# A change to a kernel

A Trainium2 kernel in raw Bass. Each change is traced through the code before it is run; then its result is given, and at the end why.

## The inputs

From the reference program:

~~~python
D_MODEL = 1024
BATCH = 1
SEQ = 2048
DEPTH = 1
SSD_HEAD_DIM = 64
SSD_HEADS = D_MODEL // SSD_HEAD_DIM
D_SSD = SSD_HEADS * SSD_HEAD_DIM
SSD_GROUPS = 2
SSD_HEADS_PER_GROUP = SSD_HEADS // SSD_GROUPS
D_STATE = 128
SSD_CONV = 4
SSD_CHUNK = 128
CONV_DIM = D_SSD + 2 * SSD_GROUPS * D_STATE
GM_HEAD_DIM = 128
GM_HEADS = D_MODEL // GM_HEAD_DIM
D_GM = GM_HEADS * GM_HEAD_DIM
GM_CHUNK = 128
D_MIX = D_SSD + D_GM
N_IN = D_SSD + CONV_DIM + SSD_HEADS + 2 * D_GM
D_FF = ((8 * D_MODEL // 3 + 255) // 256) * 256
FF_CONV = 3
N_MOD = 6
EPS = 1e-6
kernel_name = "hybrid_ssd_gmlp_convffn_adaln"
_drawn_inputs = setup_inputs
def setup_inputs(seed: int = 0) -> dict:
    key = jax.random.key(seed)
    ks = jax.random.split(key, 24)
    f32 = jnp.float32
    L = DEPTH
    nrm = lambda k, shape, sc: jax.random.normal(k, shape, f32) * sc
    gain = lambda k, shape: 1.0 + 0.1 * jax.random.normal(k, shape, f32)
    dt0 = jnp.exp(jax.random.uniform(ks[9], (L, SSD_HEADS), f32, math.log(1e-3), math.log(1e-1)))
    return {
        "x": nrm(ks[0], (BATCH, SEQ, D_MODEL), 1.0),
        "c": nrm(ks[1], (BATCH, D_MODEL), 1.0),
        "ada_w": nrm(ks[2], (L, D_MODEL, N_MOD * D_MODEL), 0.5 * D_MODEL ** -0.5),
        "ada_b": nrm(ks[3], (L, N_MOD * D_MODEL), 0.01),
        "norm1_g": gain(ks[4], (L, D_MODEL)),
        "norm2_g": gain(ks[5], (L, D_MODEL)),
        "w_in": nrm(ks[6], (L, D_MODEL, N_IN), D_MODEL ** -0.5),
        "ssd_conv_w": nrm(ks[7], (L, SSD_CONV, CONV_DIM), SSD_CONV ** -0.5),
        "ssd_conv_b": nrm(ks[8], (L, CONV_DIM), 0.01),
        "ssd_dt_bias": dt0 + jnp.log(-jnp.expm1(-dt0)),
        "ssd_a_log": jnp.log(jax.random.uniform(ks[10], (L, SSD_HEADS), f32, 1.0, 16.0)),
        "ssd_d": gain(ks[11], (L, SSD_HEADS)),
        "ssd_norm_g": gain(ks[12], (L, D_SSD)),
        "gm_vnorm_g": gain(ks[13], (L, D_GM)),
        "gm_ws": nrm(ks[14], (L, GM_HEADS, GM_CHUNK, GM_CHUNK), GM_CHUNK ** -0.5),
        "gm_bs": gain(ks[15], (L, GM_HEADS, GM_CHUNK)),
        "gm_out_g": gain(ks[16], (L, D_GM)),
        "w_out": nrm(ks[17], (L, D_MIX, D_MODEL), D_MIX ** -0.5),
        "ff_up": nrm(ks[18], (L, D_MODEL, 2 * D_FF), D_MODEL ** -0.5),
        "ff_conv_w": nrm(ks[19], (L, FF_CONV, D_FF), FF_CONV ** -0.5),
        "ff_conv_b": nrm(ks[20], (L, D_FF), 0.01),
        "ff_down": nrm(ks[21], (L, D_FF, D_MODEL), D_FF ** -0.5),
        "final_g": gain(ks[22], (D_MODEL,)),
    }
def setup_inputs(seed=0):
    import zlib
    import numpy as np
    out = dict(_drawn_inputs(seed))
    spreads = {}
    factors = {'ada_b': 4.204,
     'ssd_conv_b': 8.0,
     'ssd_d': 3.812,
     'ssd_norm_g': 2.809,
     'gm_vnorm_g': 4.716,
     'gm_bs': 3.466,
     'gm_out_g': 2.724,
     'ff_conv_b': 37.749}
    for name, (base, spread) in spreads.items():
        noise = np.random.default_rng([zlib.crc32(name.encode()), seed]).standard_normal(out[name].shape)
        drawn = base * np.exp(spread * noise) if base else spread * noise
        out[name] = __import__('jax').numpy.asarray(drawn.astype(out[name].dtype))
    for name, factor in factors.items():
        out[name] = (out[name] * factor).astype(out[name].dtype)
    return out
~~~

## The kernel

This version passes the check below. Parts that the changes do not touch are left out, as marked.

~~~python
import concourse.bass as bass
from concourse import mybir
from contextlib import ExitStack
def hybrid_decoder_trunk(nc, x, c, ada_w, ada_b, norm1_g, norm2_g, w_in, ssd_conv_w, ssd_conv_b, ssd_dt_bias,
                         ssd_a_log, ssd_d, ssd_norm_g, gm_vnorm_g, gm_ws, gm_bs, gm_out_g, w_out, ff_up,
                         ff_conv_w, ff_conv_b, ff_down, final_g, out):
    F32, F32R, I32 = mybir.dt.float32, mybir.dt.float32r, mybir.dt.int32
    ALU, ACT = mybir.AluOpType, mybir.ActivationFunctionType
    P, W = 128, 512
    _, SEQ, D = x.shape
    BT = W
    NB, NT = SEQ // BT, BT // P
    KD = D // P
    NH = ssd_d.shape[1]
# ... lines 15 to 20 left out
    KF = DFF // P
# ... lines 22 to 25 left out
    XBC, UV, Z, OUT, UP, DOWN = 0, 3 * KD, 7 * KD, 9 * KD, 9 * KD + 4 * KD, 13 * KD + (KF // 2) * KD
    UNITS = DOWN + 2 * KF
    G_UV, G_Z, G_OUT, G_UP, G_DOWN = 3, 7, 9, 11, 11 + KF // 2
    GROUPS = G_DOWN + 2
    S_Z, S_OUT, S_UP, S_DOWN = 3, 5, 7, 7 + KF // 2
    STAGED = 4 * (S_DOWN + 2)
    CONVS = KX + KF
    RING, LEAD, SP_LEAD = 4, 3, 4
    assert UNITS % RING == 0 and XBC % RING == UV % RING == Z % RING == OUT % RING == UP % RING == DOWN % RING == 0
    ctx = ExitStack()
    with ctx:
        place = [nc.sbuf_base + 31 & ~31]
        def fixed(name, shape, dt, at=None):
            n = 4
            for s in shape[1:]:
                n *= s
            if at is None:
                at = place[0]
                place[0] += n + 31 & ~31
            return nc.alloc_sbuf_tensor_at(name, shape, dt, offset=at), at
        w_raw, _ = fixed("w_raw", [P, RING, W], F32)
        w_hi, _ = fixed("w_hi", [P, RING, W], F32R)
        w_lo, _ = fixed("w_lo", [P, RING, W], F32R)
        x2, _ = fixed("x2", [P, NT, D], F32)
        h_hi, h_at = fixed("h_hi", [P, KD, BT], F32R)
        h_lo, _ = fixed("h_lo", [P, KD, BT], F32R)
        region, r_at = fixed("region", [P, 24, 1024], F32)
        KB = 1024
        xT, _ = fixed("xT", [P, KD, BT], F32, r_at)
        bcT, _ = fixed("bcT", [P, 4, BT], F32, r_at + 16 * KB)
        arow, _ = fixed("arow", [P, NH, P], F32, r_at + 24 * KB)
        gmT_hi, _ = fixed("gmT_hi", [P, KD, BT], F32R, r_at)
        gmT_lo, _ = fixed("gmT_lo", [P, KD, BT], F32R, r_at + 16 * KB)
        u_sb, _ = fixed("u_sb", [P, 2, NT, W], F32, r_at + 32 * KB)
        xn2, _ = fixed("xn2", [P, NT, D], F32, r_at + 32 * KB)
        v_sb, _ = fixed("v_sb", [P, 2, NT, W], F32, r_at + 48 * KB)
        yT_hi, _ = fixed("yT_hi", [P, KD, BT], F32R, r_at + 48 * KB)
        yT_lo, _ = fixed("yT_lo", [P, KD, BT], F32R, r_at + 64 * KB)
        xs, _ = fixed("xs", [P, D], F32, r_at + 64 * KB)
        xdt, _ = fixed("xdt", [P, D], F32, r_at + 68 * KB)
        xdec, _ = fixed("xdec", [P, D], F32, r_at + 72 * KB)
        sv_tmp, _ = fixed("sv_tmp", [P, 2, D], F32, r_at + 64 * KB)
        vg_bc, _ = fixed("vg_bc", [P, D], F32, r_at + 72 * KB)
        b_tok, _ = fixed("b_tok", [P, 2, P], F32, r_at + 76 * KB)
        cbm, _ = fixed("cbm", [P, 2, P], F32, r_at + 77 * KB)
        dl, _ = fixed("dl", [P, 2, NH], F32, r_at + 78 * KB)
        dex, _ = fixed("dex", [P, 2, NH], F32, r_at + 78 * KB + 512)
        y_sb, _ = fixed("y_sb", [P, NT, D], F32, r_at + 80 * KB)
        g_hi, _ = fixed("g_hi", [P, KF, BT], F32R, r_at)
        g_lo, _ = fixed("g_lo", [P, KF, BT], F32R, r_at + 2 * KF * KB)
        ADA_RING = 8
        ada_t, _ = fixed("ada_t", [P, ADA_RING, MODS // 2], F32, r_at)
        xn01, xn_at = fixed("xn01", [P, 2, D], F32)
        acsT, _ = fixed("acsT", [NH, BT], F32, xn_at)
        daT, _ = fixed("daT", [NH, BT], F32, xn_at + 2 * KB)
        dt_t, _ = fixed("dt_t", [P, NT, NH], F32, xn_at + 4 * KB)
        dt_b, _ = fixed("dt_b", [P, NT, NH], F32, xn_at + 4 * KB + 256)
        da_t, _ = fixed("da_t", [P, NT, NH], F32, xn_at + 4 * KB + 512)
        acs_t, _ = fixed("acs_t", [P, NT, NH], F32, xn_at + 4 * KB + 768)
        eacs_t, _ = fixed("eacs_t", [P, NT, NH], F32, xn_at + 5 * KB)
        dt_e, _ = fixed("dt_e", [P, NT, NH], F32, xn_at + 5 * KB + 256)
# ... lines 87 to 104 stand in the diff
        R_FW, R_FB, R_BS = 0, 3 * KF, 4 * KF
        ROWS_B = 4 * KF + GH
        col_a, _ = fixed("col_a", [P, ROWS_A], F32)
        col_b, _ = fixed("col_b", [P, ROWS_B], F32)
        NM = MODS // P
        mod_c, _ = fixed("mod_c", [P, NM], F32)
        halo_x, _ = fixed("halo_x", [P, KX, 3], F32)
        halo_f, _ = fixed("halo_f", [P, KF, 2], F32)
        small, _ = fixed("small", [P, 3, NH], F32)
        stats, _ = fixed("stats", [P, 2, 6], F32)
        mv, _ = fixed("mv", [P, 8, 2], F32)
        ms, _ = fixed("ms", [P, 8], F32)
        rt, _ = fixed("rt", [P, 8], F32)
# ... lines 118 to 123 stand in the diff
        rows_m, _ = fixed("rows_m", [P, P], F32, xn_at + KB)
        wdt_raw, _ = fixed("wdt_raw", [P, KD, NH], F32, xn_at + 2 * KB)
        ws_raw, _ = fixed("ws_raw", [P, GH, P], F32, xn_at + 4 * KB)
        mod_row, _ = fixed("mod_row", [1, MODS], F32, h_at)
        def bank(name):
            return ctx.enter_context(nc.psum_tensor(name, [P, W], F32))
        main = [bank(f"main{i}") for i in range(4)]
        pair = [ctx.enter_context(nc.psum_tensor(f"pair{i}", [P, 2, W], F32)) for i in range(2)]
        aux = [pair[i // 2][:, i % 2, :] for i in range(4)]
        mod_d = nc.dram_tensor("mod_scratch", [MODS], F32, kind="Internal").ap()
        acs_d = nc.dram_tensor("acs_scratch", [NB * NT, NH, P], F32, kind="Internal").ap()
        def sem(name):
            return ctx.enter_context(nc.semaphore(name))
        w_in_dma = [sem(f"w_loaded{i}") for i in range(RING)]
        w_hi_ok = sem("w_hi_ok")
        w_lo_ok = sem("w_lo_ok")
        w_used = sem("w_used")
        bank_done = sem("bank_done")
        evacuated = sem("evacuated")
        stage_used = sem("stage_used")
        conv_done = sem("conv_done")
# ... lines 145 to 156 stand in the diff
        t_done = sem("t_done")
        xs_ok = sem("xs_ok")
        cbm_ok = sem("cbm_ok")
        dl_ok, seg_ok, dex_ok, exp_ok = sem("dl_ok"), sem("seg_ok"), sem("dex_ok"), sem("exp_ok")
# ... lines 161 to 168 left out
        const_ok, rows_in, small_in, pro_dma = sem("const_ok"), sem("rows_in"), sem("small_in"), sem("pro_dma")
# ... lines 170 to 174 left out
        wdt_h, wdt_l, a_exp = sem("wdt_h"), sem("wdt_l"), sem("a_exp")
        ready = sem("ready")
        pe_past = sem("pe_past")
# ... lines 178 to 182 left out
        def _(sp):
            cw = ssd_conv_w[0].rearrange("k (j p) -> (k j) p", p=P)
            fw = ff_conv_w[0].rearrange("k (j p) -> (k j) p", p=P)
            for r, n, src in ((R_CONVW, 4 * KX, cw), (R_CONVB, KX, ssd_conv_b[0].rearrange("(j p) -> j p", p=P)),
# ... lines 187 to 191 left out
                sp.dma_start(rows_a[r:r + n, :], src).then_inc(rows_in, 16)
            sp.dma_start(mod_row[0:1, :], ada_b).then_inc(pro_dma, 16)
            for r, n, src in ((R_FW, 3 * KF, fw), (R_FB, KF, ff_conv_b[0].rearrange("(j p) -> j p", p=P)),
                              (R_BS, GH, gm_bs[0])):
                sp.dma_start(rows_b[r:r + n, :], src).then_inc(rows_in, 16)
            for i in range(2 * KD):
                half, k = i // KD, i % KD
                if i >= ADA_RING:
                    sp.wait_ge(ada_used, i - ADA_RING + 1)
                sp.dma_start(ada_t[:, i % ADA_RING, :], ada_w[0, k * P:(k + 1) * P,
                                                              half * (MODS // 2):(half + 1) * (MODS // 2)]
                             ).then_inc(ada_in[i % ADA_RING], 16)
                if i == 0:
                    for s, src in enumerate((ssd_a_log, ssd_d, ssd_dt_bias)):
                        sp.dma_start(small[:, s, :], src.broadcast_to([P, NH])).then_inc(small_in, 16)
# ... lines 207 to 213 stand in the diff
            sp.dma_start(rows_m[0:NM, :], mod_d.rearrange("(j p) -> j p", p=P)).then_inc(mrow_in, 16)
            sp.wait_ge(mod_c_ok, 1)
            sp.wait_ge(ready, 1)
            xv = x[0].rearrange("(b t p) d -> b t p d", t=NT, p=P)
            def load_x(b):
                for t in range(NT):
                    dst = xn01[:, t, :] if t < 2 else xn23[:, t - 2, :]
                    sp.dma_start(dst, xv[bass.ds(b, 1), t, :, :].squeeze(0)).then_inc(x_in, 16)
            load_x(0)
            sp.sem_inc(out_stored, 64)
            def rows(w, k):
                return w[0, k * P:(k + 1) * P, :]
            def load(b, n, src, dst_view=None):
                sp.wait_ge(w_lo_ok, b * UNITS + (n + 1))
                dst = w_raw[:, n % RING, :]
                sp.dma_start(dst if dst_view is None else dst_view(dst), src).then_inc(w_in_dma[n % RING], 16)
# ... lines 230 to 234 left out
            with sp.Fori(0, NB) as b:
                for n in range(SP_LEAD, 3 * KD):
                    xbc_unit(b, n)
                    if n == 12:
                        sp.wait_ge(out_stored, b * 64 + 64)
# ... lines 240 to 243 left out
                for cc in range(NT):
                    for k in range(KD):
                        n = UV + cc * KD + k
                        load(b, n, rows(w_in, k)[:, COL_U + cc * W:COL_U + (cc + 1) * W])
                        if k == 5:
                            if cc == 0:
                                sp.wait_ge(acs_stored, b * 16 + 16)
                            else:
                                sp.wait_ge(yd_done, b * NT + cc)
                            sp.dma_start(arow[:], acs_d[bass.ds(b * NT + cc, 1)].rearrange("o h l -> o (h l)")
                                         .broadcast_to([P, NH * P])).then_inc(arow_in, 16)
                for j in range(2):
                    for k in range(KD):
                        load(b, Z + j * KD + k, rows(w_in, k)[:, j * W:(j + 1) * W])
                        if j == 0 and k == 3:
                            sp.wait_ge(s_done, b * NT + NT)
                            sp.dma_start(vg_bc[:], gm_vnorm_g.broadcast_to([P, D])).then_inc(vg_in, 16)
                for j in range(2):
                    for k in range(2 * KD):
                        kk = (k + KD) % (2 * KD)
                        load(b, OUT + j * 2 * KD + k, rows(w_out, kk)[:, j * W:(j + 1) * W])
                with sp.Fori(0, KF // 2) as j:
                    for k in range(KD):
                        n = UP + k
                        sp.wait_ge(w_lo_ok, b * UNITS + j * KD + (n + 1))
                        src = rows(ff_up, k).rearrange("p (g n) -> p g n", g=2)[:, :, bass.ds(j * (2 * P), 2 * P)]
                        sp.dma_start(w_raw[:, n % RING, :].rearrange("p (g n) -> p g n", g=2), src
                                     ).then_inc(w_in_dma[n % RING], 16)
                nxt = (b + 1) % NB
                for j in range(2):
                    for k in range(KF):
                        load(b, DOWN + j * KF + k, rows(ff_down, k)[:, j * W:(j + 1) * W])
                        if j == 0 and k == 7:
# ... lines 277 to 282 stand in the diff
                    sp.dma_start(w_raw[:, n, :], rows(w_in, n)[:, COL_XBC:COL_XBC + W]).then_inc(w_in_dma[n], 16)
                for t in range(NT):
                    sp.wait_ge(out_ok, b * NT + (t + 1))
                    sp.dma_start(out[0].rearrange("(b t p) d -> b t p d", t=NT, p=P)[bass.ds(b, 1), t, :, :].squeeze(0),
                                 x2[:, t, :]).then_inc(out_stored, 16)
            sp.wait_ge(out_stored, 64 * (NB + 1))
        @block.gpsimd
        def _(pool):
            nc.gpsimd.memset(ident[:], 0.0).then_inc(const_ok, 1)
# ... lines 292 to 297 left out
            pool.sem_inc(w_lo_ok, RING)
            with pool.Fori(0, NB * UNITS // RING) as q:
                for s in range(RING):
                    pool.wait_ge(w_hi_ok, q * RING + (s + 1))
                    pool.wait_ge(w_used, q * RING + (s + 1))
                    nc.gpsimd.tensor_tensor(w_lo[:, s, :], w_raw[:, s, :], w_hi[:, s, :].bitcast(F32),
# ... lines 304 to 312 stand in the diff
            act.sem_inc(silu_done, 2)
            def split(b, n):
                act.wait_ge(w_in_dma[n % RING], slot_full(b, n))
                act.wait_ge(w_used, b * UNITS + (n + 1))
                nc.scalar.activation(w_hi[:, n % RING, :], w_raw[:, n % RING, :], ACT.Copy).then_inc(w_hi_ok, 1)
            def bank_ready(b, G, last, i):
                if i < 3:
# ... lines 320 to 327 stand in the diff
            def silu_tile(b, cv, src, dst):
                act.wait_ge(conv_done, b * CONVS + (cv + 1))
                nc.scalar.activation(dst, src, ACT.Silu).then_inc(silu_done, 1)
            def h_tiles(q, ks, col_scale, col_bias):
                for k in ks:
                    act.wait_ge(h_tr, q * KD + (k + 1))
                    nc.scalar.activation(h_hi[:, k, :], aux[k % 4], ACT.Identity, bias=mod_c[:, col_bias + k:col_bias + k + 1],
                                         scale=mod_c[:, col_scale + k:col_scale + k + 1]).then_inc(h_hi_ok, 1)
# ... lines 336 to 339 left out
            with act.Fori(0, NB) as b:
                at = LEAD
                for j in range(3):
                    for n in range(at, (j + 1) * KD + LEAD):
                        split(b, n)
                        if j == 0 and n == 5:
                            act.wait_ge(dt_biased, b + 1)
                            nc.scalar.activation(dt_e[:], dt_e[:], ACT.Exp, scale=-1.0).then_inc(dt_soft, 1)
# ... lines 348 to 353 left out
                    evac_to_stage(b, j, j, (j + 1) * KD - 1, ACT.Copy)
                    for i in range(4):
                        kx = 4 * j + i
                        silu_tile(b, kx, acc[:, kx % 2, :], xT[:, kx, :] if kx < KD else bcT[:, kx - KD, :])
                        if i in (1, 2):
                            split(b, (j + 1) * KD + LEAD + i - 1)
                    at = (j + 1) * KD + LEAD + 2
                for cc in range(NT):
                    n0, n1 = UV + cc * KD, UV + (cc + 1) * KD
# ... lines 363 to 375 stand in the diff
                            nc.scalar.activation(arow[:], arow[:], ACT.Exp).then_inc(exp_ok, 1)
                    for i in range(4):
                        bank_ready(b, G_UV + cc, n1 - 1, i)
                        dst = (u_sb if cc < 2 else v_sb)[:, cc % 2, i, :]
                        nc.scalar.activation(dst, main[i][:], ACT.Gelu).then_inc(evacuated, 1)
                for j in range(2):
                    for n in range(Z + j * KD + LEAD, Z + (j + 1) * KD + LEAD):
                        split(b, n)
                        if j == 1 and n == OUT + LEAD - 1:
                            for k in range(KD):
                                act.wait_ge(gm_tr, b * KD + (k + 1))
                                nc.scalar.activation(gmT_hi[:, k, :], aux[k % 4], ACT.Copy,
                                                     scale=col_a[:, R_GO + k:R_GO + k + 1]).then_inc(gm_hi_ok, 1)
# ... lines 389 to 402 stand in the diff
                        n = UP + LEAD + m
                        act.wait_ge(w_in_dma[n % RING], b * (16 * UNITS // RING) + j * (16 * KD // RING) + 16 * (n // RING + 1))
                        act.wait_ge(w_used, b * UNITS + j * KD + (n + 1))
                        nc.scalar.activation(w_hi[:, n % RING, :], w_raw[:, n % RING, :], ACT.Copy).then_inc(w_hi_ok, 1)
                    for i in range(4):
                        if i < 3:
                            act.wait_ge(bank_done, b * (3 * GROUPS) + j * 3 + (3 * G_UP + i + 1))
                        else:
                            act.wait_ge(w_used, b * UNITS + j * KD + (UP + KD + RING))
                        act.wait_ge(stage_used, b * STAGED + j * 4 + (4 * S_UP + i + 1))
                        nc.scalar.activation(stage[:, i, HALO:], main[i][:], ACT.Copy).then_inc(evacuated, 1)
# ... lines 414 to 416 left out
                for j in range(2):
                    n0 = DOWN + j * KF
# ... lines 419 to 426 left out
        def _(dve):
            steps = [0]
            def link(ins):
                steps[0] += 1
                ins.then_inc(dve_step, 1)
                dve.wait_ge(dve_step, steps[0])
            def fresh():
                dve.sem_clear(dve_step)
                steps[0] = 0
            V = nc.vector
            def rms_stats(i, parts):
                for s, part in enumerate(parts):
# ... lines 439 to 459 stand in the diff
                    link(V.tensor_scalar(acc[:, k % 2, :], aux[k % 4], mod_c[:, col_scale + k:col_scale + k + 1],
                                         mod_c[:, col_bias + k:col_bias + k + 1], ALU.mult, ALU.add))
                    V.tensor_tensor(h_lo[:, k, :], acc[:, k % 2, :], h_hi[:, k, :].bitcast(F32),
                                    ALU.subtract).then_inc(h_lo_ok, 1)
            def norm_x(p):
                tiles = [xn01[:, 0, :], xn01[:, 1, :], xn23[:, 0, :], xn23[:, 1, :]]
                dve.wait_ge(x_in, p * (16 * NT) + 16 * NT)
                for t in range(NT):
                    rms_stats(t, [tiles[t][:, 0:W], tiles[t][:, W:D]])
                rms_rstd(NT)
                for t in range(NT):
                    V.tensor_scalar(tiles[t], tiles[t], rstd[:, t:t + 1], None, ALU.mult).then_inc(xn_ok, 1)
# ... lines 472 to 474 left out
            link(V.memset(rt[:], 0.0))
            dve.wait_ge(col_tr, 2)
            V.tensor_copy(col_a[:], aux[0][:, 0:ROWS_A]).then_inc(col_ok, 1)
            V.tensor_copy(col_b[:], aux[0][:, P:P + ROWS_B]).then_inc(col_ok, 1)
            for g in range(2):
                dve.wait_ge(ws_tr, g + 1)
# ... lines 481 to 487 stand in the diff
            for half in range(2):
                for m in range(6):
                    if m == 0:
                        dve.wait_ge(ada_done, half + 1)
                    src = (main + aux)[m][0:1, :]
                    dst = mod_row[0:1, (6 * half + m) * W:(6 * half + m + 1) * W]
                    V.tensor_tensor(dst, src, dst, ALU.add).then_inc(mod_ok, 1)
            dve.wait_ge(mrow_tr, 1)
            link(V.tensor_copy(mod_c[:], aux[0][:, 0:NM]))
            V.scalar_tensor_tensor(out=mod_c[:, KD:2 * KD], in0=mod_c[:, KD:2 * KD], scalar=1.0,
                                   in1=col_a[:, R_N1:R_N1 + KD], op0=ALU.add, op1=ALU.mult)
            V.scalar_tensor_tensor(out=mod_c[:, 4 * KD:5 * KD], in0=mod_c[:, 4 * KD:5 * KD], scalar=1.0,
                                   in1=col_a[:, R_N2:R_N2 + KD], op0=ALU.add, op1=ALU.mult).then_inc(mod_c_ok, 1)
            dve.wait_ge(mod_c_ok, 1)
            V.tensor_copy(rt[:, 0:1], rt[:, 0:1]).then_inc(ready, 1)
            dve.wait_ge(ready, 1)
            norm_x(0)
            h_lows(0, range(KD), KD, 0)
            dve.sem_inc(stage_used, 4)
# ... lines 507 to 512 stand in the diff
                                       ).then_inc(dt_biased, 1)
                dve.wait_ge(dt_soft, b + 1)
                link(V.tensor_scalar(dt_s[:], dt_e[:], 2.0, None, ALU.add))
                link(V.reciprocal(dt_s[:], dt_s[:]))
                link(V.tensor_tensor(dt_s[:], dt_s[:], dt_e[:], ALU.mult))
                link(V.tensor_tensor(dt_q[:], dt_s[:], dt_s[:], ALU.mult))
                link(V.tensor_scalar(dt_p[:], dt_q[:], 1.0 / 19.0, None, ALU.mult))
# ... lines 520 to 527 left out
                V.tensor_tensor(da_t[:], dt_t[:], small[:, 0, :].unsqueeze(1).broadcast_to([P, NT, NH]),
                                ALU.mult).then_inc(da_ok, 1)
# ... lines 530 to 537 left out
                def conv(cv, i, taps, halo, wcol, bcol, a):
                    K = taps
# ... lines 540 to 542 left out
                    for tap in range(K - 1):
                        lo = HALO - (K - 1) + tap
                        ins = V.scalar_tensor_tensor(out=acc[:, a, :], in0=stage[:, i, lo:lo + W], scalar=wcol(tap),
# ... lines 546 to 548 left out
                        else:
                            ins.then_inc(conv_done, 1)
                def full(G, i):
                    dve.wait_ge(evacuated, b * (4 * GROUPS) + (4 * G + i + 5))
                for j in range(3):
                    for i in range(4):
# ... lines 555 to 559 left out
                        V.tensor_copy(halo_x[:, kx, :], stage[:, i, W:]).then_inc(stage_used, 1)
# ... lines 561 to 566 left out
                for cc in range(NT):
# ... lines 568 to 578 left out
                    V.tensor_tensor(cbm[:], aux[2][:, 2 * P:4 * P].rearrange("p (g n) -> p g n", g=2),
                                    tri[:].unsqueeze(1).broadcast_to([P, 2, P]), ALU.mult).then_inc(cbm_ok, 1)
# ... lines 581 to 583 left out
                    V.tensor_tensor(heads(xdec[:]), heads(xdt[:]), dex[:, 0, :].unsqueeze(2)
                                    .broadcast_to([P, NH, HD]), ALU.mult).then_inc(xdec_ok, 1)
# ... lines 586 to 593 left out
                    for g in range(2):
                        hs = slice(g * NH // 2, (g + 1) * NH // 2)
                        last = V.tensor_tensor(arow[:, hs, :], arow[:, hs, :], cbm[:, g, :].unsqueeze(1)
# ... lines 597 to 608 left out
                    V.tensor_tensor(y_sb[:, cc, :], y_sb[:, cc, :], pair[1][:].rearrange("p g n -> p (g n)"),
                                    ALU.add).then_inc(yd_used, 1)
# ... lines 611 to 618 left out
                for t in range(NT):
                    dve.wait_ge(sv_done, b * NT + (t + 1))
                    V.tensor_tensor(sv_tmp[:, t % 2, :], pair[t % 2][:].rearrange("p g n -> p (g n)"), vg_bc[:],
                                    ALU.mult).then_inc(sv_used, 1)
                    dve.wait_ge(sv_used, b * NT + (t + 1))
                    for h in range(GH):
                        uu = u_sb[:, h // 4, t, (h % 4) * P:(h % 4 + 1) * P]
                        last = V.scalar_tensor_tensor(out=uu, in0=sv_tmp[:, t % 2, h * P:(h + 1) * P],
# ... lines 627 to 634 left out
                def gate_y(j):
                    for t in range(NT):
                        full(G_Z + j, t)
                        yy = y_sb[:, t, j * W:(j + 1) * W]
                        V.tensor_tensor(yy, yy, stage[:, t, HALO:], ALU.mult).then_inc(stage_used, 1)
# ... lines 640 to 647 left out
                dve.wait_ge(stage_used, b * STAGED + (4 * (S_Z + 2) + 4))
# ... lines 649 to 651 left out
                rms_rstd(8)
                for t in range(NT):
                    for j in range(2):
                        yy = y_sb[:, t, j * W:(j + 1) * W]
                        last = V.tensor_scalar(yy, yy, rstd[:, j * NT + t:j * NT + t + 1], None, ALU.mult)
                    last.then_inc(y_ok, 1)
                for k in range(KD):
                    dve.wait_ge(y_hi_ok, b * KD + (k + 1))
# ... lines 660 to 679 stand in the diff
                    fresh()
                    for i in range(2):
                        m = j * 2 + i
                        dve.wait_ge(evacuated, b * (4 * GROUPS) + j * 4 + (4 * G_UP + i + 5))
# ... lines 684 to 686 left out
                        V.tensor_copy(halo_f[:, bass.ds(m, 1), :].squeeze(1), stage[:, i, W + 1:]).then_inc(stage_used, 1)
                    for i in range(2):
# ... lines 689 to 692 left out
                        link(V.tensor_tensor(val, val, acc[:, i, :], ALU.mult))
                        link(V.tensor_copy(g_hi[:, bass.ds(m, 1), :].squeeze(1), val))
                        V.tensor_tensor(g_lo[:, bass.ds(m, 1), :].squeeze(1), val,
                                        g_hi[:, bass.ds(m, 1), :].squeeze(1).bitcast(F32), ALU.subtract
                                        ).then_inc(stage_used, 1)
# ... lines 698 to 704 stand in the diff
                for t in range(NT):
                    rms_stats(t, [x2[:, t, 0:W], x2[:, t, W:D]])
                rms_rstd(NT)
                for t in range(NT):
                    V.scalar_tensor_tensor(out=x2[:, t, :], in0=x2[:, t, :], scalar=rstd[:, t:t + 1], in1=fg_bc[:],
                                           op0=ALU.mult, op1=ALU.mult).then_inc(out_ok, 1)
        @block.tensor
        def _(pe):
            T = nc.tensor
            pe.wait_ge(const_ok, 4)
# ... lines 715 to 721 stand in the diff
                    last.then_inc(ws_tr, 1)
            pe.wait_ge(cact_ok, 1)
            pe.wait_ge(col_ok, 2)
            pe.wait_ge(ws_ok, 2)
            banks = main + aux
# ... lines 727 to 737 left out
            T.transpose(aux[0][:, 0:NM], rows_m[0:NM, :], ident[0:NM, 0:NM]).then_inc(mrow_tr, 1)
            def h_transpose(q, ks, tiles):
                for k in ks:
                    if k >= 4:
                        pe.wait_ge(h_lo_ok, q * KD + (k - 3))
# ... lines 743 to 747 left out
            pe.wait_ge(xn_ok, NT)
            h_transpose(0, range(KD), xn)
            pe.wait_ge(h_lo_ok, KD)
            pe.sem_inc(w_used, RING)
            def unit(n_at, n, G_at, first, last, mms):
                pe.wait_ge(w_lo_ok, n_at)
                for i in range(4):
                    if first:
                        pe.wait_ge(evacuated, G_at + (i + 1))
                    for p, (a, w) in enumerate(mms(i)):
                        ins = T.matmul(main[i][:], a, w, start=first and p == 0, stop=last and p == 2)
                    if last and i < 3:
                        ins.then_inc(bank_done, 1)
                ins.then_inc(w_used, 1)
            def tokens_out(hi, lo, k, s):
                return lambda i: ((hi[:, k, i * P:(i + 1) * P], w_hi[:, s, :]), (hi[:, k, i * P:(i + 1) * P], w_lo[:, s, :]),
                                  (lo[:, k, i * P:(i + 1) * P], w_hi[:, s, :]))
            def channels_out(k, s):
                return lambda i: ((w_hi[:, s, i * P:(i + 1) * P], h_hi[:, k, :]), (w_hi[:, s, i * P:(i + 1) * P], h_lo[:, k, :]),
                                  (w_lo[:, s, i * P:(i + 1) * P], h_hi[:, k, :]))
            with pe.Fori(0, NB) as b:
                def run(n, G, k, K, mms):
                    unit(b * UNITS + (n + 1 + RING), n, b * (4 * GROUPS) + 4 * G, k == 0, k == K - 1, mms)
                for j in range(3):
# ... lines 772 to 784 stand in the diff
                                last = T.transpose(aux[3][0:NH, t * P:(t + 1) * P], da_t[:, t, :], ident[:])
                            last.then_inc(da_tr, 1)
                        if j == 1 and k == 1:
                            pe.wait_ge(acs_ok, b + 1)
                            pe.sem_inc(pe_past, 1)
                            for t in range(NT):
                                last = T.transpose(aux[3][:, t * NH:(t + 1) * NH], acsT[:, t * P:(t + 1) * P],
                                                   ident[0:NH, 0:NH])
                            last.then_inc(acs_tr, 1)
                def chunk_scores(cc):
                    ts = slice(cc * P, (cc + 1) * P)
# ... lines 796 to 823 left out
                def chunk_ydiag(cc):
                    pe.wait_ge(att_ok, b * NT + (cc + 1))
                    pe.wait_ge(yoff_used, b * NT + (cc + 1))
                    for h in range(NH):
                        o = (h % (NH // 2)) * HD
                        last = T.matmul(aux[2 + h // (NH // 2)][:, o:o + HD], arow[:, h, :], xdt[:, h * HD:(h + 1) * HD],
                                        start=True, stop=True)
                    last.then_inc(yd_done, 1)
                for cc in range(NT):
                    for k in range(KD):
# ... lines 834 to 840 stand in the diff
                        if k == 7:
                            chunk_state(cc)
                def spatial(t):
                    pe.wait_ge(v_ok, b * NT + (t + 1))
# ... lines 845 to 872 left out
                for j in range(2):
                    for k in range(KD):
# ... lines 875 to 881 left out
                            spatial(2)
                        if j == 1 and k == 1:
                            spatial(3)
                        if j == 1 and k == 6:
# ... lines 886 to 909 stand in the diff
                    for k in range(KF):
                        if j == 0:
                            if k == 0:
                                pe.wait_ge(stage_used, b * STAGED + (4 * S_DOWN))
                            if k >= KF - 2:
# ... lines 915 to 921 stand in the diff
                pe.wait_ge(h_lo_ok, b * (2 * KD) + 3 * KD)
_INS = ['x', 'c', 'ada_w', 'ada_b', 'norm1_g', 'norm2_g', 'w_in', 'ssd_conv_w', 'ssd_conv_b', 'ssd_dt_bias',
        'ssd_a_log', 'ssd_d', 'ssd_norm_g', 'gm_vnorm_g', 'gm_ws', 'gm_bs', 'gm_out_g', 'w_out', 'ff_up',
        'ff_conv_w', 'ff_conv_b', 'ff_down', 'final_g']
# ... lines 926 to 940 left out
~~~

## The check

Each version is built for the chip and then run in the instruction-level simulator with its race detector on. The run must end, and the outputs must be finite and agree with the reference within bounds. A version can fail by a data race, a semaphore race, a deadlock, NaN or inf, wrong values, a read of memory that it has not written, or a refusal by the build. The simulator fills memory that was never written with NaN and refuses most reads of bytes that still belong to an earlier tile. The race detector takes semaphore waits and drains, with what follows from them, as order. Queue order serves between TensorE's matmuls and transposes, except in the row-tile case below; on another engine it does not order a compute instruction's write after an earlier compute instruction's read, whatever the distance. It also counts as data races, when nothing orders them, two engines on one PSUM bank and 32-partition quadrant, reads included; two matmuls from different row tiles of one tiling mode into one bank and quadrant; and two Pool instructions in which different Q7 cores both read or both write the same 16 partitions, the cores being counted from each operand's start partition. A wait on an engine's compute instruction covers its earlier compute instructions. Most reads of SBUF or PSUM bytes last written under another tensor's name are refused, padding included.

## Change 1, to the kernel above

~~~diff
--- before.py
+++ after.py
@@ -87,18 +87,18 @@
         dt_s, _ = fixed("dt_s", [P, NT, NH], F32, xn_at + 5 * KB + 512)
         dt_q, _ = fixed("dt_q", [P, NT, NH], F32, xn_at + 5 * KB + 768)
         dt_p, _ = fixed("dt_p", [P, NT, NH], F32, xn_at + 7 * KB)
+        stats2, _ = fixed("stats2", [P, NT, 2, 6], F32, xn_at + 7 * KB + 256)
         HALO, SW = 3, W + 3
         stage, s_at = fixed("stage", [P, 4, SW], F32)
         xn23, _ = fixed("xn23", [P, 2, D], F32, s_at)
         acc, _ = fixed("acc", [P, 2, W], F32)
         g_bc, _ = fixed("g_bc", [P, D], F32)
-        fg_bc, _ = fixed("fg_bc", [P, D], F32)
+        fg_bc, _ = fixed("fg_bc", [P, D], F32, r_at + 92 * KB)
         state, _ = fixed("state", [P, D], F32)
         wsT, _ = fixed("wsT", [P, GH, P], F32)
         ident, _ = fixed("ident", [P, P], F32)
         tri, _ = fixed("tri", [P, P], F32)
-        wdt_hi, _ = fixed("wdt_hi", [P, KD, NH], F32R)
-        wdt_lo, _ = fixed("wdt_lo", [P, KD, NH], F32R)
+        wdt, _ = fixed("wdt", [P, 2 * KD * NH + P - NH], F32R)
         R_CONVW, R_CONVB = 0, 4 * KX
         R_SN, R_GO, R_N1, R_N2, R_C = 5 * KX, 5 * KX + KD, 5 * KX + 2 * KD, 5 * KX + 3 * KD, 5 * KX + 4 * KD
         ROWS_A = 5 * KX + 5 * KD
@@ -118,6 +118,7 @@
         rstd, _ = fixed("rstd", [P, 8], F32)
         c_act, _ = fixed("c_act", [P, KD], F32)
         zeros, _ = fixed("zeros", [NH, P], F32, xn_at + 6 * KB)
+        print(nc.sbuf_usable_end-place[0])
         assert place[0] <= nc.sbuf_usable_end, (place[0], nc.sbuf_usable_end)
         rows_a, _ = fixed("rows_a", [P, P], F32, xn_at)
         rows_b, _ = fixed("rows_b", [P, P], F32, xn_at + 512)
@@ -145,12 +146,13 @@
         silu_done = sem("silu_done")
         x_in = sem("x_in")
         xn_ok = sem("xn_ok")
+        rstd_ok, xn_act_ok = sem("rstd_ok"), sem("xn_act_ok")
         h_tr = sem("h_tr")
         h_hi_ok, h_lo_ok = sem("h_hi_ok"), sem("h_lo_ok")
         x2_in = sem("x2_in")
         g2_in = sem("g2_in")
         vg_in = sem("vg_in")
-        dt_mm, dt_biased, dt_soft = sem("dt_mm"), sem("dt_biased"), sem("dt_soft")
+        dt_mm, dtT_ok, dt_tr, dt_biased, dt_soft = (sem(n) for n in ("dt_mm", "dtT_ok", "dt_tr", "dt_biased", "dt_soft"))
         da_ok, da_tr, acs_ok, acs_tr = sem("da_ok"), sem("da_tr"), sem("acs_ok"), sem("acs_tr")
         acs_t_ok, eacs_ok, acs_stored = sem("acs_t_ok"), sem("eacs_ok"), sem("acs_stored")
         arow_in = sem("arow_in")
@@ -207,7 +209,6 @@
                     sp.dma_start(ws_raw[:], gm_ws[0].rearrange("h t s -> t h s")).then_inc(small_in, 16)
                     sp.dma_start(wdt_raw[:], w_in[0, :, COL_DT:COL_U].rearrange("(k p) n -> p k n", p=P)
                                  ).then_inc(small_in, 16)
-                    sp.dma_start(fg_bc[:], final_g.unsqueeze(0).broadcast_to([P, D])).then_inc(small_in, 16)
             sp.wait_ge(mod_ok, 12)
             sp.dma_start(mod_d.unsqueeze(0), mod_row[0:1, :]).then_inc(mod_stored, 16)
             sp.wait_ge(mod_stored, 16)
@@ -277,6 +278,7 @@
                             sp.wait_ge(stage_used, b * STAGED + (4 * S_DOWN + 4))
                             sp.dma_start(g_bc[:], mod_d[5 * D:6 * D].unsqueeze(0).broadcast_to([P, D])
                                          ).then_inc(g2_in, 16)
+                            sp.dma_start(fg_bc[:], final_g.unsqueeze(0).broadcast_to([P, D])).then_inc(g2_in, 16)
                             load_x(nxt)
                 for n in range(SP_LEAD):
                     sp.wait_ge(w_lo_ok, b * UNITS + (UNITS + n + 1))
@@ -304,9 +306,9 @@
                                             ALU.subtract).then_inc(w_lo_ok, 1)
         @block.scalar
         def _(act):
-            act.wait_ge(small_in, 96)
+            act.wait_ge(small_in, 80)
             nc.scalar.activation(small[:, 0, :], small[:, 0, :], ACT.Exp).then_inc(a_exp, 1)
-            nc.scalar.activation(wdt_hi[:], wdt_raw[:], ACT.Copy).then_inc(wdt_h, 1)
+            nc.scalar.activation(wdt[:, 0:KD * NH].rearrange("p (k n) -> p k n", k=KD), wdt_raw[:], ACT.Copy).then_inc(wdt_h, 1)
             act.wait_ge(col_ok, 2)
             nc.scalar.activation(c_act[:], col_a[:, R_C:R_C + KD], ACT.Silu).then_inc(cact_ok, 1)
             act.sem_inc(evacuated, 4)
@@ -320,8 +322,8 @@
                     act.wait_ge(bank_done, b * (3 * GROUPS) + (3 * G + i + 1))
                 else:
                     act.wait_ge(w_used, b * UNITS + (last + 1 + RING))
-            def evac_to_stage(b, G, S, last, func):
-                for i in range(4):
+            def evac_to_stage(b, G, S, last, func, banks=range(4)):
+                for i in banks:
                     bank_ready(b, G, last, i)
                     act.wait_ge(stage_used, b * STAGED + (4 * S + i + 1))
                     nc.scalar.activation(stage[:, i, HALO:], main[i][:], func).then_inc(evacuated, 1)
@@ -363,13 +365,13 @@
                     at = max(at, n0 + LEAD)
                     for n in range(at, n1 + LEAD):
                         split(b, n)
-                        if n == n0 + 7:
+                        if n == n0 + (8 if cc == 0 else 7):
                             act.wait_ge(t_done, b * NT + (cc + 1))
                             for h in range(2):
                                 nc.scalar.activation(xs[:, h * W:(h + 1) * W], aux[h], ACT.Copy).then_inc(xs_ok, 1)
                             nc.scalar.activation(b_tok[:], aux[2][:, 0:2 * P].rearrange("p (g n) -> p g n", g=2),
                                                  ACT.Copy).then_inc(xs_ok, 1)
-                        if n == n0 + 8:
+                        if n == n0 + (9 if cc == 0 else 8):
                             act.wait_ge(dl_ok, b * NT + (cc + 1))
                             nc.scalar.activation(dex[:], dl[:], ACT.Exp).then_inc(dex_ok, 1)
                             act.wait_ge(seg_ok, b * NT + (cc + 1))
@@ -389,14 +391,24 @@
                     evac_to_stage(b, G_Z + j, S_Z + j, Z + (j + 1) * KD - 1, ACT.Silu)
                 for j in range(2):
                     n0 = OUT + 2 * j * KD
-                    for n in range(n0 + LEAD, n0 + 2 * KD + LEAD):
+                    for n in range(n0 + LEAD, n0 + 2 * KD + (0 if j else LEAD)):
                         split(b, n)
                         if j == 0 and n in (n0 + LEAD + 6, n0 + LEAD + 7):
                             for k in range(4) if n == n0 + LEAD + 6 else range(4, KD):
                                 act.wait_ge(y_tr, b * KD + (k + 1))
                                 nc.scalar.activation(yT_hi[:, k, :], aux[k % 4], ACT.Copy,
                                                      scale=col_a[:, R_SN + k:R_SN + k + 1]).then_inc(y_hi_ok, 1)
-                    evac_to_stage(b, G_OUT + j, S_OUT + j, n0 + 2 * KD - 1, ACT.Copy)
+                    if j == 0:
+                        evac_to_stage(b, G_OUT, S_OUT, n0 + 2 * KD - 1, ACT.Copy)
+                evac_to_stage(b, G_OUT + 1, S_OUT + 1, UP - 1, ACT.Copy, range(3))
+                split(b, UP)
+                split(b, UP + 1)
+                evac_to_stage(b, G_OUT + 1, S_OUT + 1, UP - 1, ACT.Copy, (3,))
+                split(b, UP + 2)
+                act.wait_ge(rstd_ok, b + 1)
+                for t in (2, 3):
+                    nc.scalar.activation(xn2[:, t, :], x2[:, t, :], ACT.Copy, scale=rstd[:, t:t + 1]
+                                         ).then_inc(xn_act_ok, 1)
                 h_tiles(b * 2 + 1, range(KD), 4 * KD, 3 * KD)
                 with act.Fori(0, KF // 2) as j:
                     for m in range(KD):
@@ -439,21 +451,24 @@
                     last = V.bn_stats(stats[:, s, :], part)
                 link(last)
                 link(V.bn_aggr(mv[:, i, :], stats[:, 0:len(parts), :]))
-            def rms_rstd(n):
-                link(V.tensor_copy(rt[:, 0:n], mv[:, 0:n, 0]))
-                link(V.tensor_tensor(ms[:, 0:n], rt[:, 0:n], rt[:, 0:n], ALU.mult))
+            def rms_rstd(n, done=None):
+                link(V.tensor_tensor(ms[:, 0:n], mv[:, 0:n, 0], mv[:, 0:n, 0], ALU.mult))
                 link(V.scalar_tensor_tensor(out=ms[:, 0:n], in0=ms[:, 0:n], scalar=EPS, in1=mv[:, 0:n, 1],
                                             op0=ALU.add, op1=ALU.add))
                 link(V.tensor_scalar(rt[:, 0:n].bitcast(I32), ms[:, 0:n].bitcast(I32), 1, None,
                                      ALU.arith_shift_right))
                 link(V.tensor_scalar(rstd[:, 0:n].bitcast(I32), rt[:, 0:n].bitcast(I32), -1.0, float(0x5F3759DF),
                                      ALU.mult, ALU.add))
-                for _ in range(3):
+                for it in range(3):
                     link(V.tensor_tensor(rt[:, 0:n], rstd[:, 0:n], rstd[:, 0:n], ALU.mult))
                     link(V.scalar_tensor_tensor(out=rt[:, 0:n], in0=rt[:, 0:n], scalar=-0.5, in1=ms[:, 0:n],
                                                 op0=ALU.mult, op1=ALU.mult))
-                    link(V.scalar_tensor_tensor(out=rstd[:, 0:n], in0=rt[:, 0:n], scalar=1.5, in1=rstd[:, 0:n],
-                                                op0=ALU.add, op1=ALU.mult))
+                    ins = V.scalar_tensor_tensor(out=rstd[:, 0:n], in0=rt[:, 0:n], scalar=1.5, in1=rstd[:, 0:n],
+                                                 op0=ALU.add, op1=ALU.mult)
+                    if it == 2 and done is not None:
+                        ins.then_inc(done, 1)
+                    else:
+                        link(ins)
             def h_lows(q, ks, col_scale, col_bias):
                 for k in ks:
                     dve.wait_ge(h_hi_ok, q * KD + (k + 1))
@@ -481,7 +496,9 @@
                 V.tensor_tensor(wsT[:, 4 * g:4 * g + 4, :], aux[2 + g].rearrange("p (h n) -> p h n", h=4),
                                 tri[:].unsqueeze(1).broadcast_to([P, 4, P]), ALU.mult).then_inc(ws_ok, 1)
             dve.wait_ge(wdt_h, 1)
-            link(V.tensor_tensor(wdt_lo[:], wdt_raw[:], wdt_hi[:].bitcast(F32), ALU.subtract))
+            V.memset(wdt[:, 2 * KD * NH:].bitcast(F32), 0.0)
+            link(V.tensor_tensor(wdt[:, KD * NH:2 * KD * NH].rearrange("p (k n) -> p k n", k=KD), wdt_raw[:],
+                                 wdt[:, 0:KD * NH].rearrange("p (k n) -> p k n", k=KD).bitcast(F32), ALU.subtract))
             dve.wait_ge(a_exp, 1)
             link(V.tensor_scalar(small[:, 0, :], small[:, 0, :], -1.0, None, ALU.mult))
             dve.wait_ge(pro_dma, 16)
@@ -507,6 +524,8 @@
             with dve.Fori(0, NB) as b:
                 fresh()
                 dve.wait_ge(dt_mm, b + 1)
+                V.tensor_copy(daT[:], aux[3][0:NH, :]).then_inc(dtT_ok, 1)
+                dve.wait_ge(dt_tr, b + 1)
                 link(V.tensor_tensor(dt_b[:], aux[3][:, 0:NT * NH].rearrange("p (t h) -> p t h", h=NH),
                                      small[:, 2, :].unsqueeze(1).broadcast_to([P, NT, NH]), ALU.add))
                 V.scalar_tensor_tensor(out=dt_e[:], in0=dt_b[:], scalar=-1.0, in1=dt_b[:], op0=ALU.mult, op1=ALU.max
@@ -660,20 +679,25 @@
                     V.scalar_tensor_tensor(out=yT_lo[:, k, :], in0=aux[k % 4], scalar=col_a[:, R_SN + k:R_SN + k + 1],
                                            in1=yT_hi[:, k, :].bitcast(F32), op0=ALU.mult, op1=ALU.subtract
                                            ).then_inc(y_lo_ok, 1)
-                def residual(G, j):
-                    for t in range(NT):
+                def residual(G, j, tiles=range(NT)):
+                    for t in tiles:
                         full(G, t)
                         link(V.tensor_tensor(stage[:, t, HALO:], stage[:, t, HALO:], g_bc[:, j * W:(j + 1) * W], ALU.mult))
                         V.tensor_tensor(x2[:, t, j * W:(j + 1) * W], x2[:, t, j * W:(j + 1) * W], stage[:, t, HALO:],
                                         ALU.add).then_inc(stage_used, 1)
                 dve.wait_ge(x2_in, b * 32 + 32)
                 residual(G_OUT, 0)
-                residual(G_OUT + 1, 1)
-                dve.wait_ge(stage_used, b * STAGED + (4 * (S_OUT + 2) + 4))
-                for t in range(NT):
-                    rms_stats(t, [x2[:, t, 0:W], x2[:, t, W:D]])
-                rms_rstd(NT)
-                for t in range(NT):
+                dve.wait_ge(stage_used, b * STAGED + (4 * (S_OUT + 1) + 4))
+                for t in range(NT):
+                    V.bn_stats(stats2[:, t, 0, :], x2[:, t, 0:W])
+                for t in range(NT):
+                    residual(G_OUT + 1, 1, (t,))
+                    dve.wait_ge(stage_used, b * STAGED + (4 * (S_OUT + 1) + t + 5))
+                    link(V.bn_stats(stats2[:, t, 1, :], x2[:, t, W:D]))
+                    link(V.bn_aggr(mv[:, t, :], stats2[:, t, :, :]))
+                rms_rstd(NT, rstd_ok)
+                dve.wait_ge(rstd_ok, b + 1)
+                for t in range(2):
                     V.tensor_scalar(xn2[:, t, :], x2[:, t, :], rstd[:, t:t + 1], None, ALU.mult).then_inc(xn_ok, 1)
                 h_lows(b * 2 + 1, range(KD), 4 * KD, 3 * KD)
                 with dve.Fori(0, KF // 2) as j:
@@ -698,7 +722,7 @@
                 fresh()
                 norm_x(b + 1)
                 h_lows(b * 2 + 2, range(KD), KD, 0)
-                dve.wait_ge(g2_in, b * 16 + 16)
+                dve.wait_ge(g2_in, b * 32 + 32)
                 residual(G_DOWN, 0)
                 residual(G_DOWN + 1, 1)
                 dve.wait_ge(stage_used, b * STAGED + (4 * (S_DOWN + 2) + 4))
@@ -715,7 +739,7 @@
             pe.wait_ge(rows_in, 160)
             T.transpose(aux[0][:, 0:ROWS_A], rows_a[0:ROWS_A, :], ident[0:ROWS_A, 0:ROWS_A]).then_inc(col_tr, 1)
             T.transpose(aux[0][:, P:P + ROWS_B], rows_b[0:ROWS_B, :], ident[0:ROWS_B, 0:ROWS_B]).then_inc(col_tr, 1)
-            pe.wait_ge(small_in, 96)
+            pe.wait_ge(small_in, 80)
             for h in range(GH):
                 last = T.transpose(aux[2 + h // 4][:, (h % 4) * P:(h % 4 + 1) * P], ws_raw[:, h, :], ident[:])
                 if h % 4 == 3:
@@ -772,13 +796,19 @@
                     for k in range(KD):
                         run(j * KD + k, j, k, KD, channels_out(k, k % RING))
                         if j == 0 and k == 1:
+                            for kk in range(KD):
+                                for p, (w, a) in enumerate(((0, h_hi), (0, h_lo), (1, h_hi))):
+                                    last = T.matmul(aux[3], wdt[:, (w * KD + kk) * NH:(w * KD + kk) * NH + P],
+                                                    a[:, kk, :], start=kk == 0 and p == 0,
+                                                    stop=kk == KD - 1 and p == 2)
+                            last.then_inc(dt_mm, 1)
+                        if j == 0 and k == 2:
+                            pe.wait_ge(dtT_ok, b + 1)
+                            pe.sem_inc(pe_past, 1)
                             for t in range(NT):
-                                ts = slice(t * P, (t + 1) * P)
-                                for kk in range(KD):
-                                    for p, (a, w) in enumerate(((h_hi, wdt_hi), (h_hi, wdt_lo), (h_lo, wdt_hi))):
-                                        last = T.matmul(aux[3][:, t * NH:(t + 1) * NH], a[:, kk, ts], w[:, kk, :],
-                                                        start=kk == 0 and p == 0, stop=kk == KD - 1 and p == 2)
-                            last.then_inc(dt_mm, 1)
+                                last = T.transpose(aux[3][:, t * NH:(t + 1) * NH], daT[:, t * P:(t + 1) * P],
+                                                   ident[0:NH, 0:NH])
+                            last.then_inc(dt_tr, 1)
                         if j == 0 and k == 5:
                             pe.wait_ge(da_ok, b + 1)
                             for t in range(NT):
@@ -834,7 +864,7 @@
                         run(UV + cc * KD + k, G_UV + cc, k, KD, tokens_out(h_hi, h_lo, k, k % RING))
                         if k == 1 and cc:
                             chunk_ydiag(cc - 1)
-                        if k == 3:
+                        if k == (4 if cc == 0 else 3):
                             chunk_scores(cc)
                         if k == 5:
                             chunk_yoff(cc)
@@ -886,24 +916,35 @@
                             gm_transpose(range(4))
                         if j == 1 and k == 7:
                             gm_transpose(range(4, KD))
+                def out_ops(k):
+                    ops = (gmT_hi, gmT_lo) if k < KD else (yT_hi, yT_lo)
+                    return tokens_out(*ops, k % KD, k % RING)
                 for j in range(2):
-                    for k in range(2 * KD):
+                    for k in range(2 * KD - (RING if j else 0)):
                         if j == 0 and k < KD:
                             pe.wait_ge(gm_lo_ok, b * KD + (k + 1))
                         if j == 0 and k >= KD:
                             pe.wait_ge(y_lo_ok, b * KD + (k - KD + 1))
-                        ops = (gmT_hi, gmT_lo) if k < KD else (yT_hi, yT_lo)
-                        run(OUT + j * 2 * KD + k, G_OUT + j, k, 2 * KD, tokens_out(*ops, k % KD, k % RING))
+                        run(OUT + j * 2 * KD + k, G_OUT + j, k, 2 * KD, out_ops(k))
                         if j == 0 and k == 6:
                             y_transpose(range(4))
                         if j == 0 and k == 7:
                             y_transpose(range(4, KD))
-                pe.wait_ge(xn_ok, b * (2 * NT) + 2 * NT)
+                pe.wait_ge(w_lo_ok, b * UNITS + (UP + RING))
+                for i in range(4):
+                    for k in range(2 * KD - RING, 2 * KD):
+                        for p, (a, w) in enumerate(out_ops(k)(i)):
+                            ins = T.matmul(main[i][:], a, w, start=False, stop=k == 2 * KD - 1 and p == 2)
+                        if i == 3:
+                            ins.then_inc(w_used, 1)
+                        elif k == 2 * KD - 1:
+                            ins.then_inc(bank_done, 1)
+                pe.wait_ge(xn_ok, b * (NT + 2) + 2)
+                pe.wait_ge(xn_act_ok, b * 2 + 2)
                 h_transpose(b * 2 + 1, range(KD), [xn2[:, t, :] for t in range(NT)])
-                pe.wait_ge(h_lo_ok, b * (2 * KD) + 2 * KD)
-                pe.sem_inc(pe_past, 1)
                 with pe.Fori(0, KF // 2) as j:
                     for k in range(KD):
+                        pe.wait_ge(h_lo_ok, b * (2 * KD) + (KD + k + 1))
                         unit(b * UNITS + j * KD + (UP + k + 1 + RING), UP + k, b * (4 * GROUPS) + j * 4 + 4 * G_UP,
                              k == 0, k == KD - 1, channels_out(k, k % RING))
                 for j in range(2):
@@ -915,7 +956,7 @@
                                 pe.wait_ge(stage_used, b * STAGED + (4 * S_DOWN + 4 - (KF - 1 - k)))
                         run(DOWN + j * KF + k, G_DOWN + j, k, KF, tokens_out(g_hi, g_lo, k, (j * KF + k) % RING))
                         if j == 0 and k == 13:
-                            pe.wait_ge(xn_ok, b * (2 * NT) + 3 * NT)
+                            pe.wait_ge(xn_ok, b * (NT + 2) + (NT + 2 + NT))
                             h_transpose(b * 2 + 2, range(4), xn)
                         if j == 0 and k == 16:
                             h_transpose(b * 2 + 2, range(4, KD), xn)
~~~

### Trace

**1. Hunks in order.**
- Buffers: `stats2` added at `xn_at + 7 KB + 256`; `fg_bc` moved to `r_at + 92 KB`; `wdt` replaces `wdt_hi`/`wdt_lo`; a `print` is added.
- Semaphores: `rstd_ok`, `xn_act_ok`, `dtT_ok`, `dt_tr`.
- `fg_bc` DMA moves from the prologue (`small_in` 96 to 80) to the DOWN phase under `g2_in`.
- ACT: `evac_to_stage` takes `banks`; cc = 0 triggers move one unit later; the second OUT half ends in split evacuation; ACT writes `xn2` tiles 2 and 3 on `xn_act_ok`.
- DVE: `rms_rstd` drops a copy and takes `done`; pad memset; `daT` copy; residual is mixed with statistics; only two `xn2` tiles stay on DVE; `g2_in` wait 32 per trip.
- PE: dt matmul is transposed into `aux[3]`, then transposed back; last four OUT units are reordered by bank; `xn_ok` thresholds change; `h_lo_ok` is waited on per k in UP.

**2. Space and overlays.** KD = 8, NH = 16, NT = 4, KF = 22. `wdt` takes 368*4 = 1472 bytes against 1024 before, while `fg_bc` gives back 4096, so the total shrinks. `stats2` is 4*2*6*4 = 192 bytes at 7 KB + 256 to 7 KB + 448. `dt_p` ends at 7 KB + 256, `zeros` at 6 KB + 512, and `xn01` at 8 KB, so nothing live collides. `fg_bc` occupies 92 to 96 KB of a 96 KB region. `g_lo` ends at 88 KB; `y_sb` tile 3 is its only neighbour of that time. The SP DMA follows `sp.wait_ge(stage_used, b * STAGED + (4 * S_DOWN + 4))`, later than every UP step, and `y_sb` was transposed long before that.

**3. DMA counts.** Three `small` loads, `ws_raw` and `wdt_raw` make 5*16 = 80, matching both printed waits. `g2_in` receives 32 per trip and DVE waits for `b * 32 + 32`, the full sum. The Trainium skill's DMA page says only a full count means the data has landed; the full sum needs all increments of both DMAs. The next trip's DMAs follow DVE progress past that wait.

**4. The new dt product.** The highest slice starts at 15*16 = 240 and ends at 368, exactly the tensor's width. Columns 0:128 are written by ACT, 128:256 by the subtraction and 256:368 by the memset, all under `wdt`. The `link` on the subtraction also covers the memset ahead of it. Output `aux[3]` is 128 x 512 fp32, one bank. `start` comes once at kk = 0, p = 0 and the group is closed before other use. DVE copies rows 0:16 to `daT` and raises `dtT_ok`; PE waits for b + 1, transposes into `aux[3]`, and DVE waits on `dt_tr`. Bank access is therefore in turn. Can ACT deadlock at n == 5 on `dt_biased`? PE reaches k == 2 with units 0 to 5 already split, so `dt_tr` arrives. That loop advances.

**5. cc = 0 shift.** `chunk_scores(0)` follows unit k = 4. ACT's split of n0 + 8 needs the slot of n0 + 4, which that unit frees first; `t_done` then comes directly afterwards. n0 + 9 is within the range ending at n0 + 10. The bodies of `chunk_scores` and the DVE part are left out.

**6. `rms_rstd` and residual.** The square reads `mv[:, 0:n, 0]` after a linked `bn_aggr`. The last instruction carries `rstd_ok`, and both DVE and ACT wait for b + 1. In the loop over t, DVE waits for `4 * (S_OUT + 1) + t + 5`: the initial 4, plus 4*(S_OUT + 1) through the first OUT half, plus t + 1, which is the exact count. The first-half `bn_stats` finish before the linked second-half ones.

**7. Reordered OUT tail.** PE waits for `w_lo_ok` UP + 4 = initial 4 plus all units up to UP - 1. Banks 0, 1 and 2 complete with `bank_done`, then bank 3 raises `w_used` once per k. ACT evacuates 0 to 2, then `split(b, UP)` needs `w_used` UP + 1, which the first k of bank 3 gives; UP + 1 needs UP + 2; bank 3 needs UP + 4, given by the fourth. No cycle arises. The `stop=False` group stays open across units with `start=False`, one group per bank.

**8. `xn_ok` counted by hand.** `norm_x(0)` raises `xn_ok` to 4 before the loop. In trip b the loop `for t in range(2)` gives 2, then `norm_x(b + 1)` gives 4, so a trip adds 6.
- Trip 0: starts at 4, is 6 after `xn2`, 10 after `norm_x`.
- Trip 1: starts at 10, 12 after `xn2`, 16 at the end.
- Trip 3: starts at 22, 24 after `xn2`.

PE's wait before the second transpose is `pe.wait_ge(xn_ok, b * (NT + 2) + 2)`: 2, 8, 14, 20 for b = 0 to 3. The values needed are 6, 12, 18, 24. It is short by NT, the prologue's four. The old form `b * (2 * NT) + 2 * NT` gave 8 at b = 0, which did include them. The later wait `b * (NT + 2) + (NT + 2 + NT)` gives 10 at b = 0, which is right. So the first wait passes at once on every trip.

**9. Does another line order tiles 0 and 1?** PE also has `pe.wait_ge(xn_act_ok, b * 2 + 2)`. ACT raises it after `act.wait_ge(rstd_ok, b + 1)` and its own writes of tiles 2 and 3. ACT waits on nothing DVE does after `rstd_ok`. DVE's writes `V.tensor_scalar(xn2[:, t, :], ...)` for t = 0 and 1 come after `rstd_ok`, carrying only `xn_ok`. `h_transpose` waits on `h_lo_ok` only for k >= 4; for k = 0 to 3 its printed head has no wait, and the transposes read all four tiles of `xn2`. Lines 743 to 747 are left out, but they serve three calls with different `q`, and the `xn_ok` waits stand outside at each call. `h_lo_ok` for k >= 4 is itself a result of those first transposes. PE's reads of `xn2[:, 0, :]` and `xn2[:, 1, :]` are thus not ordered after DVE's writes.

**10. Which symptom appears?** DVE's two fp32 tile writes are likely shorter than ACT's two activations: about 0.83 ns per element on ACT against a doubled DVE rate. So the bytes are probably in place by then, and stale data under the name `u_sb` is less likely. Between two engines the detector accepts only waits and drains, with what follows from them, as order, and none exists here, so the pair is reported regardless of timing.

**11. Remaining places.** The UP wait `b * (2 * KD) + (KD + k + 1)` matches: h_lo_ok is 8 + 16b before, 16 + 16b after. `rstd` is rewritten by `norm_x` only after the h tiles have passed through PE and ACT. ACT's `xn2` writes over `u_sb` follow `rstd_ok`, later than the gm transposes.

**12. Weighing.** One fault stands: the `xn_ok` threshold lacks the prologue's 4, leaving DVE writes and PE reads of `xn2` tiles 0 and 1 unordered in the first trip. It holds on every schedule. The forecast is a data race.

Verdict before the run: it fails with a data race (chance of passing: 4 in 100).

### Result

The version failed with a data race.

~~~text
RaceCondition: Single-core race (core 0)
READ(xn2_62) without proper synchronization with prior op WRITE(xn2_62) which is DVE instruction #484, but this READ is only synchronized with DVE instructions through #483.
Prior Instruction I-3513 : DVE TensorScalarPtr wait:S[rstd_ok]>=R[DVE_tmp_2637] out=[dt.float32@xn2_62_set:[[4096, 128], [1, 1024]]] in=[dt.float32@x2_52_set:[[4096, 128], [1, 1024]], dt.float32@rstd_112_set:[[8, 128], [1, 1]]] op0=AluOpType.mult reverse0=False op1=AluOpType.bypass reverse1=False apply_transpose=False is_tensor_scalar_addr=False is_scalar_tensor_tensor=False is_tensor_tensor_scan=False negate_second_output=False  update:S[xn_ok]++1
Current Instruction I-6175 :  PE Matmult wait:S[xn_act_ok]>=R[PE_tmp_6172] out=[dt.float32@pair0_set:[[1024, 128], [1, 128]]] in=[dt.float32@ident_99_set:[[128, 128], [1, 128]], dt.float32@xn2_62_set:[[4096, 128], [1, 128]]] start_tensor_calc=True stop_tensor_calc=True is_transpose=True tile_size=(128, 128) tile_position=(0, 0) 
~~~

## Trying a fix

Steps 8 and 9 found this fault. The prior op, DVE #484 with `xn_ok`, is an `xn2` write; PE's transpose, waiting on `xn_act_ok`, reaches only #483, likely the `rstd_ok` carrier. PE's first in-loop `xn_ok` threshold needs the prologue's NT; the later `xn_ok` threshold already has it.

~~~diff
--- before.py
+++ after.py
@@ -940,5 +940,5 @@
                         elif k == 2 * KD - 1:
                             ins.then_inc(bank_done, 1)
-                pe.wait_ge(xn_ok, b * (NT + 2) + 2)
+                pe.wait_ge(xn_ok, b * (NT + 2) + (NT + 2))
                 pe.wait_ge(xn_act_ok, b * 2 + 2)
                 h_transpose(b * 2 + 1, range(KD), [xn2[:, t, :] for t in range(NT)])
~~~

The threshold becomes 6, 12, 18, 24, exactly the count after both DVE writes in each trip, while `xn_act_ok` covers tiles 2 and 3. DVE reaches those writes without needing the transposes, so no deadlock arises. No buffer or increment changes. What remains is a fault that the early stop hid, such as `fg_bc` over `y_sb`, the UP loop without its `pe_past` increment, or a later trip's reuse; the printed lines show none. Chance of passing: 82 in 100.

The patched version passed the check.

The run confirms that the threshold of 6, 12, 18, 24 orders PE's transposes after DVE's `xn2` writes in the simulator; the patched version was not run on a chip. The patch cures the fault with the exact count and adds no order beyond need. It gives up only the early start that was the fault; the split between DVE and ACT stays. The other hunks passed together, and no run tested one alone.

## Why change 1 failed

The deciding rule is arithmetic from the code: a threshold on a semaphore that the prologue also raises, and that nothing clears in between, has to include the prologue's share. Before the change `b * (2 * NT) + 2 * NT` included it, with 8 at b = 0. The Trainium skill's architecture page says that engines synchronize only through semaphores and that unsynced access is a real hazard, so a chip is exposed too; stale bytes on a chip were not observed.

The trace in hindsight. The forecast was right, and the cause is the true one. Steps 8 and 9 decided it. Step 8 holds, and so does the conclusion of step 9.

Step 9 miscounts the calls of `h_transpose`: four are printed, with three values of `q`. The last, `h_transpose(b * 2 + 2, range(4, KD), xn)`, has no `xn_ok` wait directly before it; the wait at `k == 13` covers it as well. The call that races has its own wait, so the conclusion is not touched.

Step 12: "in the first trip" is too narrow; the wait is 4 short in all four trips, as step 8 itself counted.

Step 5 left the bodies of `chunk_scores` and the DVE part unseen, step 9 the rest of `h_transpose`, and step 10's timing was an estimate. The patched version, which differs from the failing one only in this wait, settles for the simulator the doubts about space, the dt product, the reordered tail and the moved `fg_bc`.

To carry over. When a change splits a producer's increments between two engines, recount the old semaphore's value from the prologue through each trip and check that every later threshold still includes the prologue's share, unless the semaphore is cleared in between; a wait on the other engine orders only what that engine itself waited for, besides its own work.
